# A change to a kernel

A Trainium2 kernel in Tile for eight cores. Each change is traced through the code before it is run; then its result is given, and at the end why.

## The inputs

From the reference program:

~~~python
D_MODEL = 1024
BATCH = 1
SEQ = 1024
DEPTH = 2
PLE_DIM = 256
HEAD_DIM = 128
A_HEADS = D_MODEL // HEAD_DIM
A_WIDTH = A_HEADS * HEAD_DIM
B_HEADS = D_MODEL // HEAD_DIM
B_WIDTH = B_HEADS * HEAD_DIM
MIX_HEADS = A_HEADS + B_HEADS
EVEN_WIDTH = A_WIDTH + B_WIDTH
EVEN_IN = 3 * A_WIDTH + 3 * B_WIDTH + 2 * B_HEADS + EVEN_WIDTH
LRU_WIDTH = 2 * D_MODEL
LRU_BLOCKS = 16
LRU_BLOCK = LRU_WIDTH // LRU_BLOCKS
LRU_C = 8.0
CONV_WIDTH = 4
CHUNK = 64
N_EVEN = (DEPTH + 1) // 2
N_ODD = DEPTH // 2
EPS = 1e-6
kernel_name = "hybrid_hgrn2_gdn_rglru_trunk"
~~~

The reference program's inputs, by name, type and shape, before any split over the cores:

~~~text
x: bfloat16 [1, 1024, 1024]
p: bfloat16 [2, 1, 1024, 256]
even_norm: bfloat16 [1, 1024]
even_w_in: bfloat16 [1, 1024, 8208]
hgrn_lb_logits: bfloat16 [1, 1024]
gdn_conv_w: bfloat16 [1, 4, 3072]
gdn_a_log: bfloat16 [1, 8]
gdn_dt_bias: bfloat16 [1, 8]
even_head_norm: bfloat16 [1, 2048]
even_w_out: bfloat16 [1, 2048, 1024]
odd_norm: bfloat16 [1, 1024]
odd_w_in: bfloat16 [1, 1024, 4096]
lru_conv_w: bfloat16 [1, 4, 2048]
lru_conv_b: bfloat16 [1, 2048]
lru_w_a: bfloat16 [1, 16, 128, 128]
lru_b_a: bfloat16 [1, 2048]
lru_w_x: bfloat16 [1, 16, 128, 128]
lru_b_x: bfloat16 [1, 2048]
lru_lambda: bfloat16 [1, 2048]
odd_w_out: bfloat16 [1, 2048, 1024]
ple_norm: bfloat16 [2, 1024]
ple_gate_w: bfloat16 [2, 1024, 1024]
ple_proj_w: bfloat16 [2, 256, 1024]
final_norm: bfloat16 [1024]
~~~

## The kernel

This version passes the check below.

~~~python
import contextlib
import concourse.bass as bass
from concourse import mybir
from concourse.kernels.custom_comms.operand import get_peer_info
from concourse.libnrt import PhysicalAddress, logical_to_physical_core_id
ALL = ("core_a", "core_b", "hbm")
F32 = mybir.dt.float32
BF = mybir.dt.bfloat16
AF = mybir.ActivationFunctionType
OP = mybir.AluOpType
GROUPS = [list(range(8))]
EPS = 1e-6
def input_shard_spec():
    return {
        "p": (None, None, ALL, None),
        "lru_conv_w": (None, None, ALL),
        "lru_conv_b": (None, ALL),
        "lru_w_a": (None, ALL, None, None),
        "lru_b_a": (None, ALL),
        "lru_w_x": (None, ALL, None, None),
        "lru_b_x": (None, ALL),
        "lru_lambda": (None, ALL),
        "gdn_a_log": (None, ALL),
        "gdn_dt_bias": (None, ALL),
    }
def kernel(tc, ins, outs):
    nc = tc.nc
    out = outs[0]
    PE, DVE, ACT, POOL, SP = nc.tensor, nc.vector, nc.scalar, nc.gpsimd, nc.sync
    with contextlib.ExitStack() as st:
        sb = st.enter_context(tc.sbuf_pool(name="sb", bufs=1))
        ps = st.enter_context(tc.psum_pool(name="ps", bufs=1))
        st.enter_context(nc.allow_non_contiguous_dma(reason="small columns"))
        ALIAS = dict(junkd="KlA", ta0="td0", aa0="td1", TH0="tdT0", ti0="tdT1", ta1="UW", aa1="KQ", TH1="ff", ti1="U", mu0="vk0", mu1="vk1", hh0="td0", hh1="UW", tm2="DT0",
                     sgo0="va", sgo1="AT", xc1="KlA", dlw="dgw", yR2="w2", x2="U", x3_1="td1", yR="ff",
                     gw="xall", wodd="w1", pw0="w2", pw1="sg", fnb="masks", xs="Q0", x2b="KS", xpT="zT2", xoT="LTs",
                     fo="AT", xc0="QP", tm0="KlA", tm1="X1", x3b="KS", pj0="td0", pj1="Q0", ip="td1", it="tdT0", xf="tdT1", geb="U", tho00="thb0", tho01="thb1", tho10="KS", tho11="TQ", xg="U")
        PSB = dict(pi=2, pg0=2, pg1=2, ph=2)
        turn = [0]
        def T(shape, dt, name, tag=None, bufs=None):
            tag = tag or name
            return sb.tile(shape, dt, name=name, tag=ALIAS.get(tag, tag), bufs=bufs)
        def P(tag, shape, dt=F32):
            if tag == "pg":
                turn[0] ^= 1
                tag = f"pg{turn[0]}"
            return ps.tile(shape, dt, name=tag, tag=tag, bufs=PSB[tag])
        pid = SP.partition_id()
        class Exchange:
            def __init__(self, dst, sems):
                self.es = contextlib.ExitStack()
                self.cc = self.es.enter_context(tc.collective(replica_groups=GROUPS, shared_outs=[dst], sems=sems))
                self.n = 0
            def send(self, dst, src, **pattern):
                sem = self.cc.sems[self.n]
                self.n += 1
                inc = self.cc.remote_dma_broadcast_einops(dst, src, remote_sem=sem, **pattern)
                return lambda: self.cc.wait_inc(sem, inc, acquire=[dst])
            def a2a(self, dst, src):
                self.send(dst, src, rearrange="R P S F -> S P R F")()
            def close(self):
                self.es.close()
        x = ins["x"]
        xall = T([128, 8, 1024], BF, "xall")
        wi = ins["even_w_in"]
        w1 = T([128, 8, 640], BF, "w1")
        w2 = T([128, 8, 386], BF, "w2")
        vA = T([20, 128], BF, "vA")
        vH = T([2, 128], BF, "vH")
        vB = T([38, 128], BF, "vB")
        def ldx(c):
            SP.dma_start(out=xall[:, c, :], in_=x[0, c * 128:(c + 1) * 128, :])
        def ldw(t, i, base, n=128, stride=128):
            SP.dma_start(out=t, in_=wi[0, :, bass.ds(pid * n + base, n)].rearrange("(k p) c -> p k c", p=128))
        adt = T([128, 2], BF, "adt")
        lamr = T([2, 128], BF, "lamr")
        ldx(0)
        SP.dma_start(out=vA[0:8, :], in_=ins["even_norm"][0, :].rearrange("(r c) -> r c", c=128))
        ldx(1)
        ldx(2)
        ldx(3)
        ldw(w1[:, :, 0:128], 0, 4096)
        for s in range(3):
            SP.dma_start(out=vA[8 + 4 * s:12 + 4 * s, :], in_=ins["gdn_conv_w"][0, :, bass.ds(pid * 128 + 1024 * s, 128)])
        for i, base in [(1, 3072), (2, 5120)]:
            ldw(w1[:, :, i * 128:(i + 1) * 128], i, base)
        for i, base in enumerate([6144, 6152]):
            ldw(w2[:, :, 384 + i:385 + i], i, base, n=1)
        SP.dma_start(out=adt[:, 0:1], in_=ins["gdn_a_log"][0:1, 0:1].broadcast_to([128, 1]))
        SP.dma_start(out=adt[:, 1:2], in_=ins["gdn_dt_bias"][0:1, 0:1].broadcast_to([128, 1]))
        SP.dma_start(out=lamr[:], in_=ins["lru_lambda"][0, :].rearrange("(r c) -> r c", c=128))
        for c in range(4, 8):
            ldx(c)
        for i, base in [(3, 1024), (4, 0)]:
            ldw(w1[:, :, i * 128:(i + 1) * 128], i, base)
        for i, base in enumerate([2048, 6160, 7184]):
            ldw(w2[:, :, i * 128:(i + 1) * 128], i, base)
        for i in range(2):
            SP.dma_start(out=vH[i:i + 1, :], in_=ins["even_head_norm"][0:1, bass.ds(pid * 128 + 1024 * i, 128)])
        SP.dma_start(out=vB[0:8, :], in_=ins["odd_norm"][0, :].rearrange("(r c) -> r c", c=128))
        for i in range(2):
            SP.dma_start(out=vB[8 + 8 * i:16 + 8 * i, :], in_=ins["ple_norm"][i, :].rearrange("(r c) -> r c", c=128))
        for b in range(2):
            SP.dma_start(out=vB[24 + 4 * b:28 + 4 * b, :], in_=ins["lru_conv_w"][0, :, b * 128:(b + 1) * 128])
        for i, n in enumerate(["lru_conv_b", "lru_b_a", "lru_b_x"]):
            SP.dma_start(out=vB[32 + 2 * i:34 + 2 * i, :], in_=ins[n][0, :].rearrange("(r c) -> r c", c=128))
        pt = [T([128, 256], BF, f"pt{i}") for i in range(2)]
        for i in range(2):
            SP.dma_start(out=pt[i][:], in_=ins["p"][i, 0, :, :])
        wl = T([128, 4, 128], BF, "wl")
        for i, n in enumerate(["lru_w_a", "lru_w_x"]):
            SP.dma_start(out=wl[:, 2 * i:2 * i + 2, :], in_=ins[n][0].rearrange("b i j -> i b j"))
        wout = T([128, 16, 1024], BF, "wout")
        for k in range(4):
            SP.dma_start(out=wout[:, 4 * k:4 * k + 4, :], in_=ins["even_w_out"][0, 512 * k:512 * k + 512, :].rearrange("(k p) c -> p k c", p=128))
        ident = T([128, 128], BF, "ident")
        nhalf = T([128, 16], F32, "nhalf")
        ones = T([128, 128], F32, "ones")
        tri = T([128, 128], F32, "tri")
        mneg = T([128, 128], BF, "mneg")
        POOL.memset(ones[:], 1.0)
        wz = T([128, 512], BF, "wz", tag="grep")
        DVE.memset(wz[:], 0.0)
        pz = P("ph", [128, 512])
        for i in range(18):
            PE.matmul(pz[:], wz[:, 0:128], wz[:], start=(i == 0), stop=(i == 17))
        POOL.memset(nhalf[:], -0.5)
        POOL.affine_select(ident[:], ones[:], [[-1, 128]], OP.is_equal, 0.0, base=0, channel_multiplier=1)
        identF = T([128, 128], F32, "identF")
        POOL.affine_select(identF[:], ones[:], [[-1, 128]], OP.is_equal, 0.0, base=0, channel_multiplier=1)
        zT = [T([128, 1027], BF, f"zT{s}") for s in range(3)]
        for s in range(3):
            POOL.memset(zT[s][:, 0:3], 0.0)
        POOL.affine_select(tri[:], ones[:], [[1, 128]], OP.is_ge, 0.0, base=0, channel_multiplier=-1)
        POOL.memset(mneg[:], 0.0)
        POOL.affine_select(mneg[:], mneg[:], [[1, 128]], OP.is_ge, -1e30, base=0, channel_multiplier=-1)
        masks = T([128, 7, 128], BF, "masks")
        geb = T([128, 8, 128], BF, "geb")
        def build_masks():
            ip = T([128, 128], mybir.dt.int32, "ip")
            it = T([128, 128], mybir.dt.int32, "it")
            xf = T([128, 128], F32, "xf")
            POOL.iota(ip[:], [[0, 128]], base=0, channel_multiplier=1)
            POOL.iota(it[:], [[1, 128]], base=0, channel_multiplier=0)
            DVE.tensor_tensor(ip[:], ip[:], it[:], OP.bitwise_xor)
            DVE.tensor_copy(xf[:], ip[:])
            DVE.tensor_tensor(xf[:], xf[:], tri[:], OP.mult)
            for l in range(8):
                DVE.tensor_scalar(geb[:, l, :], xf[:], float(1 << l), None, OP.is_ge)
            DVE.tensor_tensor(masks[:], geb[:, 0:7, :], geb[:, 1:8, :], OP.subtract)
            for l in range(1, 7):
                POOL.memset(Pm[l][:], 0.0)
        def bc4(ap):
            return ap.unsqueeze(1).broadcast_to([128, 4, 128])
        sp = T([128, 2], F32, "sp")
        lam = T([2, 128], F32, "lam")
        lt = T([2, 128], F32, "lt")
        vecA = T([128, 20], F32, "vecA")
        pv = P("ph", [128, 20], BF)
        PE.transpose(pv[:], vA[:], ident[0:20, 0:20])
        DVE.tensor_copy(vecA[:], pv[:])
        gE, cW, hN = vecA[:, 0:8], (lambda i: vecA[:, 8 + i:9 + i]), (lambda j: vecH[:, j:j + 1])
        vecH = T([128, 2], F32, "vecH")
        dgw = T([128, 12, 128], BF, "dgw")
        def build_dgw():
            for i in range(12):
                DVE.tensor_scalar(dgw[:, i, :], ident[:], cW(i), None, OP.mult)
        def gscale(t, g, n):
            for k in range(0, 8, 2):
                POOL.tensor_tensor(t[:, k:k + 2, :], t[:, k:k + 2, :], g[:, k:k + 2].unsqueeze(2).broadcast_to([128, 2, n]), OP.mult)
        xnT = T([128, 8, 1024], BF, "xnT", tag="xT")
        junk = T([128, 1024], BF, "junk")
        junkd = T([128, 1024], BF, "junkd")
        ss = T([128, 8], F32, "ss")
        rx = T([128, 8], F32, "rx")
        dg = [T([128, 128], BF, f"dg{i}") for i in range(2)]
        def square(c):
            if c == 1:
                DVE.scalar_tensor_tensor(junkd[:], xall[:, c, :], 1.0 / 1024, xall[:, c, :], OP.mult, OP.mult, accum_out=ss[:, c:c + 1])
            else:
                ACT.activation(junk[:], xall[:, c, :], AF.Square, scale=1.0 / 32, accum_out=ss[:, c:c + 1])
        def rstdx(c0):
            (POOL if c0 == 0 else DVE).tensor_scalar(rx[:, c0:c0 + 2], ss[:, c0:c0 + 2], EPS, None, OP.add)
            POOL.tensor_tensor(rx[:, c0:c0 + 2], rx[:, c0:c0 + 2], nhalf[:, 0:2], OP.pow)
        def normx(c):
            DVE.tensor_scalar(dg[c % 2][:], ident[:], rx[:, c:c + 1], None, OP.mult)
            for hh in range(2):
                pp = P("pg" if c < 4 else ("pg1", "ph")[hh], [128, 4, 128])
                for k in range(4):
                    kk = hh * 4 + k
                    PE.matmul(pp[:, k, :], xall[:, c, kk * 128:(kk + 1) * 128], dg[c % 2][:], start=True, stop=True)
                dst = xnT[:, hh * 4:hh * 4 + 4, c * 128:(c + 1) * 128]
                if hh == 0:
                    ACT.copy(dst, pp[:])
                else:
                    DVE.tensor_copy(dst, pp[:])
        Q0 = T([128, 1024], BF, "Q0")
        QP = T([128, 1024], BF, "QP")
        KS = T([128, 1024], BF, "KS")
        ff = T([128, 1024], F32, "ff")
        va = T([128, 8, 128], BF, "va")
        sg = T([128, 8, 256], BF, "sg")
        ba = T([128, 8, 2], F32, "ba")
        AT = T([128, 8, 128], BF, "AT")
        KlA = T([128, 8, 128], BF, "KlA")
        U = T([128, 8, 384], BF, "U")
        yT = T([128, 2, 8, 128], BF, "yT")
        totA = T([128, 8], F32, "totA")
        SA = [None] + [T([128, 128], F32, f"SA{c}", tag=f"SA{c % 2}") for c in range(1, 8)]
        SAb = [None] + [T([128, 128], BF, f"SAb{c}") for c in range(1, 8)]
        SBb = [None] + [T([128, 128], BF, f"SBb{c}") for c in range(1, 8)]
        LTs = T([128, 7, 4, 128], BF, "LTs0", tag="LTs")
        Pm = [None] + [T([128, 4, 128], BF, f"Pm{l}") for l in range(1, 7)]
        KQ = T([128, 8, 2, 128], BF, "KQ")
        UW = T([128, 8, 256], BF, "UW")
        TQ = T([128, 8, 2, 128], BF, "TQ")
        elb = T([128, 8], F32, "elb")
        nea = T([128, 1], F32, "nea")
        dtb = T([128, 1], F32, "dtb")
        def proj1(h, i):
            hs = slice(h * 512, (h + 1) * 512)
            pp = P("pi", [128, 512])
            for k in range(8):
                PE.matmul(pp[:], w1[:, k, i * 128:(i + 1) * 128], xnT[:, k, hs], start=(k == 0), stop=(k == 7))
            if i < 3:
                dst = zT[i][:, 3 + h * 512:3 + (h + 1) * 512]
                if i == 1:
                    DVE.tensor_copy(dst, pp[:])
                else:
                    ACT.copy(dst, pp[:])
            elif i == 3:
                th = T([128, 512], F32, f"thf{h}", tag="thb0")
                ACT.activation(th[:], pp[:], AF.Tanh, scale=0.5)
                if h == 0:
                    DVE.tensor_scalar(ff[:, hs], th[:], 0.5, 0.5, OP.mult, OP.add)
                    DVE.tensor_scalar(KS[:, hs], th[:], -0.5, 0.5, OP.mult, OP.add)
                else:
                    ACT.activation(ff[:, hs], th[:], AF.Copy, scale=0.5, bias=0.5)
                    ACT.activation(KS[:, hs], th[:], AF.Copy, scale=-0.5, bias=0.5)
            else:
                ACT.copy(Q0[:, hs], pp[:])
                DVE.tensor_tensor(QP[:, hs], pp[:], ff[:, hs], OP.mult)
        def proj_ba(h):
            pp = P("pi", [128, 4, 2])
            for i in range(4):
                c = 4 * h + i
                for k in range(8):
                    PE.matmul(pp[:, i, :], xnT[:, k, c * 128:(c + 1) * 128], w2[:, k, 384:386], start=(k == 0), stop=(k == 7))
            DVE.tensor_copy(ba[:, 4 * h:4 * h + 4, :], pp[:])
        def proj2(c):
            pp = P("pi", [128, 384])
            for k in range(8):
                PE.matmul(pp[:], xnT[:, k, c * 128:(c + 1) * 128], w2[:, k, 0:384], start=(k == 0), stop=(k == 7))
            ACT.copy(va[:, c, :], pp[:, 0:128])
            ACT.activation(thS[:, c, :], pp[:, 128:384], AF.Tanh, scale=0.5)
            ACT.copy(sg[:, c, :], pp[:, 128:384])
            DVE.scalar_tensor_tensor(sg[:, c, :], thS[:, c, :], 1.0, sg[:, c, :], OP.add, OP.mult)
        def hgrn(h):
            hs = slice(h * 512, (h + 1) * 512)
            c0 = 4 * h
            ATh = AT[:, c0:c0 + 4, :]
            cs = [slice((c0 + i) * 128, (c0 + i + 1) * 128) for i in range(4)]
            pp = P("ph", [128, 4, 128])
            for i in range(4):
                PE.matmul(pp[:, i, :], KS[:, cs[i]], Q0[:, cs[i]], start=True, stop=True)
            DVE.tensor_tensor(ATh, pp[:], bc4(ident[:]), OP.mult)
            tot = ff[:, hs]
            for l in range(7):
                b = 1 << l
                n = 512 // (2 * b)
                if l < 5:
                    half = lambda ap: ap.rearrange("p (m two b) -> p m two b", two=2, b=b)[:, :, 1, :]
                    pp = P("ph", [128, 4, 64])
                    for i in range(4):
                        PE.matmul(pp[:, i, :].rearrange("p (m b) -> p m b", b=b), KS[:, cs[i]], half(QP[:, cs[i]]), start=True, stop=True)
                    ml = half(masks[:, l, :]).bitcast(mybir.dt.uint16).unsqueeze(1).broadcast_to([128, 4, 64 // b, b])
                    DVE.copy_predicated(ATh.rearrange("p c (m two b) -> p c m two b", two=2, b=b)[:, :, :, 1, :], ml,
                                        pp[:].rearrange("p c (m b) -> p c m b", b=b))
                else:
                    pp = P("ph", [128, 4, 128])
                    for i in range(4):
                        o = (c0 + i) * 128
                        for j in range(0, 128, 2 * b):
                            PE.matmul(pp[j:j + b, i, 0:b], KS[:, o + j:o + j + b], QP[:, o + j + b:o + j + 2 * b], start=True, stop=True)
                    for j in range(0, 128, 2 * b):
                        ACT.copy(AT[j:j + b, c0:c0 + 4, j + b:j + 2 * b], pp[j:j + b, :, 0:b])
                t2 = tot.rearrange("p (n two) -> p n two", two=2)
                qv = QP[:, hs].rearrange("p (n two b) -> p n two b", two=2, b=b)[:, :, 1, :]
                kv = KS[:, hs].rearrange("p (n two b) -> p n two b", two=2, b=b)[:, :, 0, :]
                DVE.tensor_tensor(qv, qv, t2[:, :, 0:1].broadcast_to([128, n, b]), OP.mult)
                POOL.tensor_tensor(kv, kv, t2[:, :, 1:2].broadcast_to([128, n, b]), OP.mult)
                nt = T([128, n], F32, f"tot{h}_{l}", tag=f"tot{l}")[:] if l < 6 else totA[:, c0:c0 + 4]
                DVE.tensor_tensor(nt, t2[:, :, 0], t2[:, :, 1], OP.mult)
                tot = nt
                yield
            pb = P("ph", [128, 4, 128], BF)
            for i in range(4):
                PE.transpose(pb[:, i, :], KS[:, cs[i]], ident[:])
            ACT.copy(KlA[:, c0:c0 + 4, :], pb[:])
            yield
        beta = T([128, 8], F32, "beta")
        eg = T([128, 8], F32, "eg")
        el = T([128, 8], F32, "el")
        g = T([128, 8], F32, "g")
        gc = T([128, 16], F32, "gc")
        ngc = T([128, 8], F32, "ngc")
        sqs = [T([128, 2, 2, 2], F32, f"sq{h}") for h in range(2)]
        rks = [T([128, 2, 2, 2], F32, f"rk{h}") for h in range(2)]
        def decays():
            DVE.tensor_copy(dtb[:], adt[:, 1:2])
            hbeta = T([128, 8], F32, "hbeta")
            ACT.activation(hbeta[:], ba[:, :, 1], AF.Tanh, scale=0.5)
            DVE.tensor_scalar(beta[:], hbeta[:], 0.5, 0.5, OP.mult, OP.add)
            bz = T([128, 8], F32, "bz")
            DVE.tensor_scalar(bz[:], ba[:, :, 0], dtb[:], None, OP.add)
            lg = T([128, 8], F32, "lg")
            xt = T([128, 1], F32, "xt")
            ACT.activation(lg[:], bz[:], AF.Abs)
            ACT.activation(lg[:], lg[:], AF.Exp, scale=-1.0)
            m1 = T([2, 1], F32, "m1")
            POOL.tensor_scalar(m1[:], ba[0:2, 7, 0:1], 0.0, -1.0, OP.mult, OP.add)
            POOL.tensor_scalar(lam[:], lamr[:], m1[:], None, OP.mult)
            ACT.activation(lt[:], lam[:], AF.Abs)
            ACT.activation(lt[:], lt[:], AF.Exp, scale=-1.0)
            ACT.activation(lg[:], lg[:], AF.Ln, bias=1.0)
            ACT.activation(lt[:], lt[:], AF.Ln, bias=1.0)
            ACT.activation(xt[:], lg[:, 0:1], AF.Exp)
            sp8 = T([128, 8], F32, "sp8")
            DVE.scalar_tensor_tensor(sp8[:], bz[:], 0.0, lg[:], OP.max, OP.add)
            DVE.scalar_tensor_tensor(lam[:], lam[:], 0.0, lt[:], OP.max, OP.add)
            DVE.tensor_scalar(g[:], sp8[:], nea[:], -1.0, OP.mult, OP.mult)
            pg = P("ph", [128, 16])
            PE.matmul(pg[:, 0:8], tri[:], g[:], start=True, stop=True)
            PE.matmul(pg[:, 8:16], ones[:], g[:], start=True, stop=True)
            DVE.tensor_copy(gc[:], pg[:])
            DVE.tensor_scalar(ngc[:], gc[:, 0:8], -1.0, None, OP.mult)
            dl = T([128, 8], F32, "dl")
            DVE.tensor_tensor(dl[:], gc[:, 8:16], gc[:, 0:8], OP.subtract)
            ACT.activation(eg[:], gc[:, 0:8], AF.Exp)
            ACT.activation(el[:], dl[:], AF.Exp)
            ACT.activation(elb[:], gc[:, 8:16], AF.Exp)
        def conv(h):
            c0 = 4 * h
            G = f"pg{h}"
            sq, rk = sqs[h], rks[h]
            G = f"pg{h}"
            for i in range(4):
                c = c0 + i
                pp = P(G, [128, 384])
                for s in range(3):
                    wo = [4, 0, 8][s]
                    for j in range(4):
                        PE.matmul(pp[:, s * 128:(s + 1) * 128], zT[s][:, c * 128 + j:c * 128 + j + 128], dgw[:, wo + j, :],
                                  start=(j == 0), stop=(j == 3))
                th = T([128, 384], F32, f"thc{c}", tag="thc", bufs=2)
                ACT.activation(th[:], pp[:], AF.Tanh, scale=0.5)
                DVE.scalar_tensor_tensor(U[:, c, :], th[:], 1.0, pp[:], OP.add, OP.mult)
                for s in range(2):
                    ACT.activation(junk[:, (2 * h + s) * 128:(2 * h + s + 1) * 128], U[:, c, s * 128:(s + 1) * 128], AF.Square, accum_out=sq[:, i // 2, s, i % 2:i % 2 + 1])
                if i % 2:
                    q = i // 2
                    DVE.tensor_scalar(rk[:, q], sq[:, q], 4 * EPS, None, OP.add)
                    POOL.tensor_tensor(rk[:, q], rk[:, q], nhalf[:, 0:4].rearrange("p (a b) -> p a b", b=2), OP.pow)
        DTs = [T([128, 4, 128], BF, f"DT{h}") for h in range(2)]
        def decay_mask(h):
            c0 = 4 * h
            G = f"pg{h}"
            grep = T([128, 4, 128], F32, f"grep{h}", tag=("grep", "KlA")[h])
            DVE.tensor_copy(grep[:], g[:, c0:c0 + 4].unsqueeze(2).broadcast_to([128, 4, 128]))
            pB = P(G, [128, 4, 128])
            for i in range(4):
                PE.matmul(pB[:, i, :], grep[:, i, :], tri[:], start=True, stop=False)
                PE.matmul(pB[:, i, :], ident[:], mneg[:], start=False, stop=True)
            DT = DTs[h]
            for i in range(4):
                ACT.activation(DT[:, i, :], pB[:, i, :], AF.Exp, bias=ngc[:, c0 + i:c0 + i + 1])
        def gdn(h):
            c0 = 4 * h
            G = f"pg{h}"
            rk, DT = rks[h], DTs[h]
            td = T([128, 4, 4, 128], BF, f"td{h}")
            vk = T([128, 4, 2, 128], BF, f"vk{h}")
            tdT = T([128, 4, 4, 128], BF, f"tdT{h}")
            for i in range(4):
                c = c0 + i
                ACT.activation(td[:, i, 0, :], U[:, c, 0:128], AF.Copy, scale=rk[:, i // 2, 0, i % 2:i % 2 + 1])
                DVE.tensor_scalar(td[:, i, 1, :], td[:, i, 0, :], beta[:, c:c + 1], None, OP.mult)
                DVE.tensor_scalar(td[:, i, 2, :], U[:, c, 128:256], rk[:, i // 2, 1, i % 2:i % 2 + 1], 128.0 ** -0.5, OP.mult, OP.mult)
                DVE.tensor_scalar(td[:, i, 3, :], td[:, i, 2, :], eg[:, c:c + 1], None, OP.mult)
                pb = P(G, [128, 4, 128], BF)
                for j in range(4):
                    PE.transpose(pb[:, j, :], td[:, i, j, :], ident[:])
                ACT.copy(tdT[:, i, :, :], pb[:])
            yield
            pN = P(G, [128, 4, 128])
            pQ = P(G, [128, 4, 128])
            for i in range(4):
                PE.matmul(pN[:, i, :], tdT[:, i, 0, :], tdT[:, i, 1, :], start=True, stop=True)
            for i in range(4):
                PE.matmul(pQ[:, i, :], tdT[:, i, 0, :], tdT[:, i, 2, :], start=True, stop=True)
            NT = T([128, 4, 128], BF, f"NT{h}")
            DVE.tensor_tensor(NT[:], pN[:], DT[:], OP.mult)
            LT = LTs if h == 0 else LTs1
            X = T([128, 4, 128], BF, f"X{h}")
            XT = T([128, 4, 128], BF, f"XT{h}")
            lmask = lambda l: (DVE if l < 5 else POOL).tensor_tensor(LT[:, l, :, :], NT[:], bc4(masks[:, l, :]), OP.mult)
            lmask(0)
            DVE.tensor_tensor(KQ[:, c0:c0 + 4, 1, :], pQ[:], DT[:], OP.mult)
            EI = T([128, 4, 128], BF, f"EI{h}", tag=f"DT{h}")
            for i in range(4):
                c = c0 + i
                ACT.activation(KQ[:, c, 0, :], td[:, i, 0, :], AF.Copy, scale=el[:, c:c + 1])
                POOL.tensor_scalar(vk[:, i, 0, :], U[:, c, 256:384], beta[:, c:c + 1], 0.5, OP.mult, OP.mult)
                POOL.tensor_scalar(vk[:, i, 1, :], td[:, i, 1, :], eg[:, c:c + 1], -1.0, OP.mult, OP.mult)
                POOL.tensor_scalar(EI[:, i, :], ident[:], elb[:, c:c + 1], None, OP.mult)
            pP = P(G, [128, 4, 128])
            for i in range(4):
                PE.matmul(pP[:, i, :], LT[:, 0, i, :], ident[:], start=True, stop=True)
            DVE.scalar_tensor_tensor(X[:], pP[:], -1.0, bc4(ident[:]), OP.mult, OP.add)
            DVE.tensor_tensor(XT[:], bc4(ident[:]), LT[:, 0, :, :], OP.subtract)
            lmask(1)
            lmask(2)
            yield
            fl = lambda ap: ap.rearrange("p a b -> p (a b)")
            for l in range(1, 7):
                b = 1 << l
                ev_ = lambda ap: ap.rearrange("p (m two b) -> p m two b", two=2, b=b)[:, :, 0, :]
                od_ = lambda ap: ap.rearrange("p (m two b) -> p m two b", two=2, b=b)[:, :, 1, :]
                cb = lambda ap: ap.rearrange("p (m b) -> p m b", b=b)
                pP = P(G, [128, 4, 64])
                for i in range(4):
                    PE.matmul(cb(pP[:, i, :]), LT[:, l, i, :], ev_(X[:, i, :]), start=True, stop=True)
                ACT.mul(ev_(fl(Pm[l][:])), cb(fl(pP[:])), -1.0)
                if l < 6:
                    pX = P(G, [128, 4, 64])
                    for i in range(4):
                        PE.matmul(cb(pX[:, i, :]), XT[:, i, :], ev_(Pm[l][:, i, :]), start=True, stop=True)
                    DVE.tensor_tensor(ev_(fl(X[:])), ev_(fl(X[:])), cb(fl(pX[:])), OP.add)
                pX = P(G, [128, 4, 64])
                for i in range(4):
                    PE.matmul(cb(pX[:, i, :]), ident[:], od_(XT[:, i, :]), start=True, stop=False)
                    PE.matmul(cb(pX[:, i, :]), Pm[l][:, i, :], od_(XT[:, i, :]), start=False, stop=True)
                ACT.copy(od_(fl(XT[:])), cb(fl(pX[:])))
                if l < 5:
                    lmask(l + 2)
                yield
            pu, pw_ = {}, {}
            for q in range(2):
                c = c0 + 2 * q
                pu[q] = P(G, [128, 2, 256])
                for i in range(2):
                    PE.matmul(pu[q][:, i, :], XT[:, 2 * q + i, :], vk[:, 2 * q + i, :, :].rearrange("p a b -> p (a b)"), start=True, stop=True)
                ACT.copy(UW[:, c:c + 2, :], pu[q][:])
            for q in range(2):
                c = c0 + 2 * q
                pw_[q] = P(G, [128, 2, 2, 128])
                for i in range(2):
                    for j, add in enumerate([EI[:, 2 * q + i, :], tdT[:, 2 * q + i, 3, :]]):
                        PE.matmul(pw_[q][:, i, j, :], ident[:], add, start=True, stop=False)
                        PE.matmul(pw_[q][:, i, j, :], UW[:, c + i, 128:256], KQ[:, c + i, j, :], start=False, stop=True)
                (ACT.copy if q == 0 else DVE.tensor_copy)(TQ[:, c:c + 2, :, :], pw_[q][:])
            yield
        oss = T([128, 4, 4], F32, "oss")
        ors = T([128, 4, 4], F32, "ors")
        def stateA(h):
            pA = P(f"pg{h}", [128, 4, 128])
            for i in range(4):
                c = 4 * h + i
                if c < 7:
                    PE.matmul(pA[:, i, :], KlA[:, c, :], va[:, c, :], start=True, stop=True)
            for i in range(4):
                c = 4 * h + i
                if c == 0:
                    DVE.tensor_copy(SA[1][:], pA[:, 0, :])
                elif c < 7:
                    DVE.scalar_tensor_tensor(SA[c + 1][:], SA[c][:], totA[:, c:c + 1], pA[:, i, :], OP.mult, OP.add)
                if c < 7:
                    (ACT.copy if h else POOL.tensor_copy)(SAb[c + 1][:], SA[c + 1][:])
        def stateB(c):
            if c >= 7:
                return
            pS = P(f"pg{c // 4}", [128, 128])
            PE.matmul(pS[:], KQ[:, c, 0, :], UW[:, c, 0:128], start=True, stop=(c == 0))
            if c > 0:
                PE.matmul(pS[:], TQ[:, c, 0, :], SBb[c][:], start=False, stop=True)
            ACT.copy(SBb[c + 1][:], pS[:])
        def out_head(h, j):
            return out_tail(h, j, out_read(h, j))
        def out_read(h, j):
            c0 = 4 * h
            G = "ph" if (h, j) == (1, 0) else f"pg{h}"
            po = P(G, [128, 4, 128])
            for i in range(4):
                c = c0 + i
                cs = slice(c * 128, (c + 1) * 128)
                if j == 0:
                    PE.matmul(po[:, i, :], AT[:, c, :], va[:, c, :], start=True, stop=(c == 0))
                    if c > 0:
                        PE.matmul(po[:, i, :], QP[:, cs], SAb[c][:], start=False, stop=True)
                else:
                    PE.matmul(po[:, i, :], KQ[:, c, 1, :], UW[:, c, 0:128], start=True, stop=(c == 0))
                    if c > 0:
                        PE.matmul(po[:, i, :], TQ[:, c, 1, :], SBb[c][:], start=False, stop=True)
            q = 2 * h + j
            for i in range(4):
              with tc.high_priority(offset=100 if q == 2 else 0):
                ACT.activation(junk[:, (4 + q) * 128:(5 + q) * 128], po[:, i, :], AF.Square, scale=2 * 128.0 ** -0.5, accum_out=oss[:, q, i:i + 1])
            POOL.tensor_scalar(ors[:, q, :], oss[:, q, :], 4.0 * EPS, None, OP.add)
            POOL.tensor_tensor(ors[:, q, :], ors[:, q, :], nhalf[:, 0:4], OP.pow)
            return po
        def out_tail(h, j, po):
            c0 = 4 * h
            q = 2 * h + j
            G = "ph" if (h, j) == (1, 0) else f"pg{h}"
            y = T([128, 4, 128], BF, f"y{q}", tag="y", bufs=2)
            for i in range(4):
                DVE.scalar_tensor_tensor(y[:, i, :], po[:, i, :], ors[:, q, i:i + 1], sg[:, c0 + i, j * 128:(j + 1) * 128], OP.mult, OP.mult)
            pb = P(G, [128, 4, 128], BF)
            for i in range(4):
                PE.transpose(pb[:, i, :], y[:, i, :], ident[:])
            if q == 3:
                DVE.tensor_scalar(yT[:, j, c0:c0 + 4, :], pb[:], hN(j), None, OP.mult)
            else:
                ACT.activation(yT[:, j, c0:c0 + 4, :], pb[:], AF.Copy, scale=hN(j))
            return y[:].rearrange("p a b -> p (a b)")
        def warm(n, src, tag="ph"):
            pd = P(tag, [128, 512])
            for i in range(n):
                PE.matmul(pd[:], ident[:], src, start=(i == 0), stop=(i == n - 1))
        for c in range(4):
            square(c)
            if c % 2:
                rstdx(c - 1)
        for c in range(4):
            normx(c)
        for c in range(4, 8):
            square(c)
            if c % 2:
                rstdx(c - 1)
        for i in range(3):
            t = w1[:, :, i * 128:(i + 1) * 128]
            if i == 2:
                gscale(t, gE, 128)
            else:
                for k in range(8):
                    DVE.tensor_scalar(w1[:, k, i * 128:(i + 1) * 128], w1[:, k, i * 128:(i + 1) * 128], gE[:, k:k + 1], None, OP.mult)
        build_dgw()
        DVE.tensor_tensor(w2[:, :, 384:386], w2[:, :, 384:386], gE.unsqueeze(2).broadcast_to([128, 8, 2]), OP.mult)
        ACT.activation(nea[:], adt[:, 0:1], AF.Exp)
        vecB = T([128, 38], F32, "vecB")
        gO, gP = vecB[:, 0:8], [vecB[:, 8:16], vecB[:, 16:24]]
        def lam_pre():
            pv = P("ph", [128, 38], BF)
            PE.transpose(pv[:], vB[:], ident[0:38, 0:38])
            DVE.tensor_copy(vecB[:], pv[:])
            pv = P("ph", [128, 2], BF)
            PE.transpose(pv[:], vH[:], ident[0:2, 0:2])
            DVE.tensor_copy(vecH[:], pv[:])
            ps_ = P("ph", [128, 2])
            PE.matmul(ps_[:], lam[:], identF[0:2, 0:2], start=True, stop=True)
            DVE.tensor_copy(sp[:], ps_[:])
        def interleave(*gens):
            live = list(gens)
            while live:
                for g in list(live):
                    if next(g, 1) == 1:
                        live.remove(g)
        def seq(*steps):
            for st_ in steps:
                if callable(st_):
                    st_()
                    yield
                else:
                    yield from st_
        for i in range(3):
            proj1(0, i)
        build_masks()
        def tailB(h):
            for c in range(4 * h, 4 * h + 4):
                stateB(c)
            yield
        def run(*gens):
            for g in gens:
                for _ in g:
                    pass
        COLS = [(0, 512), (512, 768), (768, 1024)]
        def open_acc(tags):
            return [P(t, [128, b - a]) for t, (a, b) in zip(tags, COLS)]
        def resid_part(resid, idt, pps):
            for q, (a, b) in enumerate(COLS):
                PE.matmul(pps[q][:], idt[:], resid[:, a:b], start=True, stop=False)
        def out_part(j, last, lhs, wrow, wo, pps):
            for q, (a, b) in enumerate(COLS):
                for r in range(8):
                    PE.matmul(pps[q][:], lhs[:, j, r, :], wo[:, wrow(j, r), a:b], start=False, stop=(last and r == 7))
                yield
        for c in range(4, 8):
            normx(c)
        aux = T([128, 8192], BF, "aux", tag="xall")
        LTs1 = aux[:, 0:3584].rearrange("p (l c t) -> p l c t", l=7, c=4)
        thS = aux[:, 3584:5632].rearrange("p (c n) -> p c n", c=8)
        conv(0)
        proj_ba(0)
        proj_ba(1)
        with tc.high_priority(offset=300):
            decays()
        decay_mask(0)
        for i in range(3):
            proj1(1, i)
        run(gdn(0))
        decay_mask(1)
        lam_pre()
        pT_ = [T([128, 2, 128], BF, f"pT{i}") for i in range(2)]
        for i in range(2):
            pb = P("ph", [128, 2, 128], BF)
            for k in range(2):
                PE.transpose(pb[:, k, :], pt[i][:, k * 128:(k + 1) * 128], ident[:])
            DVE.tensor_copy(pT_[i][:], pb[:])
        conv(1)
        run(gdn(1))
        gscale(w1[:, :, 384:512], gE, 128)
        gscale(w1[:, :, 512:640], gE, 128)
        for k in range(8):
            DVE.tensor_scalar(w2[:, k, 0:384], w2[:, k, 0:384], gE[:, k:k + 1], None, OP.mult)
        for h in range(2):
            with tc.high_priority(offset=(250, 150)[h]):
                for i in (3, 4):
                    proj1(h, i)
            if h == 0:
                with tc.high_priority(offset=60):
                    run(hgrn(0))
        run(tailB(0), tailB(1), hgrn(1))
        for c in range(4):
            proj2(c)
        stateA(0)
        out_head(0, 1)
        po0 = out_read(0, 0)
        po3 = out_read(1, 1)
        for c in range(4, 8):
            proj2(c)
        pw = [T([128, 2, 1024], BF, f"pw{i}") for i in range(2)]
        SP.dma_start(out=pw[0][:], in_=ins["ple_proj_w"][0].rearrange("(k p) c -> p k c", p=128))
        def pjcalc(li, tag, scale=0.5):
            pjs = T([128, 1024], BF, f"pj{li}")
            for n in range(2):
                ns = slice(n * 512, (n + 1) * 512)
                pj = P(tag, [128, 512])
                for k in range(2):
                    PE.matmul(pj[:], pT_[li][:, k, :], pw[li][:, k, ns], start=(k == 0), stop=(k == 1))
                (ACT.mul if n == 0 or li == 1 else (lambda o, i, m: DVE.tensor_scalar(o, i, m, None, OP.mult)))(pjs[:, ns], pj[:], scale)
            return pjs
        stateA(1)
        y3 = out_tail(1, 1, po3)
        out_tail(0, 0, po0)
        yR = T([128, 2, 8, 128], BF, "yR")
        ex1 = Exchange(yR[:], 2)
        ex1.a2a(yR[:, 1], yT[:, 1])
        warm(4, thS[:, 6:8, :].rearrange("p a b -> p (a b)"), "pi")
        wrow1 = lambda j, r: 8 * j + r
        xs = T([128, 1024], BF, "xs")
        SP.dma_start(out=xs[:], in_=x[0, bass.ds(pid * 128, 128), :])
        out_head(1, 0)
        hsc = T([128, 1], F32, "hsc")
        POOL.tensor_scalar(hsc[:], oss[:, 2, 3:4], 0.0, 0.5, OP.mult, OP.add)
        pj0 = pjcalc(0, "pi", hsc[:])
        pps1 = open_acc(["pi", "pi", "pg0"])
        resid_part(xs, ident, pps1)
        warm(4, y3, "pg1")
        ex1.a2a(yR[:, 0], yT[:, 0])
        run(out_part(1, False, yR, wrow1, wout, pps1))
        ex1.close()
        gw = T([128, 8, 1024], BF, "gw0", tag="gw")
        wodd = T([128, 8, 512], BF, "wodd")
        for i in range(2):
            SP.dma_start(out=wodd[:, :, i * 256:(i + 1) * 256],
                         in_=ins["odd_w_in"][0, :, bass.ds(pid * 256 + 2048 * i, 256)].rearrange("(k p) c -> p k c", p=128))
        fnb = T([128, 1024], BF, "fnb")
        SP.dma_start(out=fnb[:], in_=ins["final_norm"].rearrange("(o c) -> o c", o=1).broadcast_to([128, 1024]))
        for k in range(2):
            POOL.tensor_copy(gw[0:1, 4 * k, 0:1], yT[0:1, 0, 7, 0:1])
            SP.dma_start(out=gw[:, 4 * k:4 * k + 4, :], in_=ins["ple_gate_w"][0, 512 * k:512 * k + 512, :].rearrange("(k p) c -> p k c", p=128))
        POOL.tensor_copy(pw[1][0:1, 0, 0:1], yT[0:1, 0, 7, 0:1])
        SP.dma_start(out=pw[1][:], in_=ins["ple_proj_w"][1].rearrange("(k p) c -> p k c", p=128))
        c4 = T([128, 2], F32, "c4")
        DVE.tensor_scalar(c4[:], sp[:], -4.0, None, OP.mult)
        c4n = T([128, 2], F32, "c4n")
        DVE.tensor_scalar(c4n[:], sp[:], 4.0, None, OP.mult)
        hb = T([128, 4], F32, "hb")
        DVE.tensor_scalar(hb[:], vecB[:, 34:38], 0.5, None, OP.mult)
        dlw = T([128, 8, 128], BF, "dlw")
        for i in range(8):
            DVE.tensor_scalar(dlw[:, i, :], ident[:], vecB[:, 24 + i:25 + i], None, OP.mult)
        for k in range(8):
            DVE.tensor_scalar(wodd[:, k, :], wodd[:, k, :], gO[:, k:k + 1], None, OP.mult)
        def ple(li, part1, pps, gw_, pjs):
            x2b = T([128, 1024], BF, f"x2b_{li}", tag="x2b")
            xpT = T([128, 8, 128], BF, f"xpT{li}", tag="xpT")
            x3 = T([128, 1024], F32, f"x3_{li}")
            s_ = T([128, 12], F32, f"s2_{li}")
            pgs = open_acc(["pg0", "pg1", "pg1"])
            KS_ = [range(0, 4), range(4, 6), range(6, 8)]
            def gate(kq, qs=range(3)):
                for q in qs:
                    a, b = COLS[q]
                    for k in KS_[kq]:
                        PE.matmul(pgs[q][:], xpT[:, k, :], gw_[:, k, a:b], start=(k == 0), stop=(k == 7))
            def transp(q):
                ks = KS_[q]
                n = len(ks)
                pb = P("ph", [128, n, 128], BF)
                for i, k in enumerate(ks):
                    PE.transpose(pb[:, i, :], x2b[:, k * 128:(k + 1) * 128], ident[:])
                DVE.tensor_tensor(xpT[:, ks[0]:ks[0] + n, :], pb[:], gP[li][:, ks[0]:ks[0] + n].unsqueeze(2).broadcast_to([128, n, 128]), OP.mult)
            for q, (a, b) in enumerate(COLS):
                if q == 2:
                    transp(0)
                next(part1)
                if q == 2:
                    transp(1)
                    gate(0)
                (DVE.tensor_copy if q == 1 else ACT.copy)(x2b[:, a:b], pps[q][:])
                if q == 2:
                    transp(2)
                    for i in range(3):
                        gate(1, [i])
                        gate(2, [i])
                ACT.activation(junk[:, a:b], pps[q][:], AF.Square, scale=1.0 / 16, accum_out=s_[:, q:q + 1])
            DVE.tensor_scalar(s_[:, 3:4], s_[:, 0:1], s_[:, 1:2], 4.0 * EPS, OP.add, OP.add)
            DVE.tensor_tensor(s_[:, 4:5], s_[:, 3:4], s_[:, 2:3], OP.add)
            POOL.tensor_tensor(s_[:, 5:6], s_[:, 4:5], nhalf[:, 0:1], OP.pow)
            for q, (a, b) in enumerate(COLS):
                th = T([128, b - a], F32, f"thp{li}{q}", tag=f"thb{q}")
                ACT.activation(th[:], pgs[q][:], AF.Tanh, scale=s_[:, 5:6])
                tm = T([128, b - a], F32, f"tm{li}{q}", tag=f"tm{q}")
                DVE.scalar_tensor_tensor(tm[:], th[:], 1.0, pjs[:, a:b], OP.add, OP.mult)
                DVE.tensor_tensor(x3[:, a:b], tm[:], pps[q][:], OP.add)
                ACT.activation(junk[:, a:b], x3[:, a:b], AF.Square, scale=1.0 / 32, accum_out=s_[:, 6 + q:7 + q])
            return x3, s_
        def rstd(s_):
            DVE.tensor_scalar(s_[:, 9:10], s_[:, 6:7], s_[:, 7:8], EPS, OP.add, OP.add)
            DVE.tensor_tensor(s_[:, 10:11], s_[:, 9:10], s_[:, 8:9], OP.add)
            POOL.tensor_tensor(s_[:, 11:12], s_[:, 10:11], nhalf[:, 0:1], OP.pow)
            return s_[:, 11:12]
        x3, s3 = ple(0, out_part(0, True, yR, wrow1, wout, pps1), pps1, gw, pj0)
        x3b = T([128, 1024], BF, "x3b")
        for a, b in COLS:
            POOL.tensor_copy(x3b[:, a:b], x3[:, a:b])
        r3 = rstd(s3)
        warm(6, x3b[:, 0:512])
        DVE.tensor_scalar(dg[0][:], ident[:], r3, None, OP.mult)
        xoT = T([128, 8, 128], BF, "xoT")
        for n in range(2):
            pp = P("pg", [128, 4, 128])
            for k in range(4):
                kk = 4 * n + k
                PE.matmul(pp[:, k, :], x3b[:, kk * 128:(kk + 1) * 128], dg[0][:], start=True, stop=True)
            (ACT.copy if n == 0 else DVE.tensor_copy)(xoT[:, 4 * n:4 * n + 4, :], pp[:])
        ev = T([128, 2, 8, 512], BF, "ev", tag="xT")
        ex2 = Exchange(ev[:], 2)
        waits = [ex2.send(ev[:, n], xoT[:, 4 * n:4 * n + 4, :].rearrange("p k t -> p (k t)"), repeat="R P F -> S P R F") for n in range(2)]
        for w_ in waits:
            w_()
        ex2.close()
        warm(9, xoT[:, 0:4, :].rearrange("p a b -> p (a b)"))
        wout2 = T([128, 16, 1024], BF, "wout2", tag="wout")
        gw2 = T([128, 8, 1024], BF, "gw2", tag="gw")
        for k in range(4):
            POOL.tensor_copy(wout2[0:1, 4 * k, 0:1], ev[0:1, 1, 7, 0:1])
            SP.dma_start(out=wout2[:, 4 * k:4 * k + 4, :], in_=ins["odd_w_out"][0, 512 * k:512 * k + 512, :].rearrange("(k p) c -> p k c", p=128))
        for k in range(2):
            POOL.tensor_copy(gw2[0:1, 4 * k, 0:1], ev[0:1, 1, 7, 0:1])
            SP.dma_start(out=gw2[:, 4 * k:4 * k + 4, :], in_=ins["ple_gate_w"][1, 512 * k:512 * k + 512, :].rearrange("(k p) c -> p k c", p=128))
        zo = [T([128, 1027], BF, f"zo{b}", tag=f"zT{b}") for b in range(2)]
        y2T = T([128, 2, 8, 128], BF, "y2T", tag="yT")
        for b in range(2):
            POOL.memset(zo[b][:, 0:3], 0.0)
        L = []
        for b in range(2):
            d = {}
            for nm, dt_ in [("xc", BF), ("ta", F32), ("aa", F32), ("TH", F32), ("ti", BF), ("mu", BF), ("hh", BF), ("sgo", BF)]:
                d[nm] = T([128, 1024], dt_, f"{nm}_{b}", tag=f"{nm}{b}")
            L.append(d)
        def mm_odd(pp, col, h, ks):
            for k in ks:
                PE.matmul(pp[:].rearrange("p (r t) -> p r t", r=4), wodd[:, k, col:col + 128],
                          ev[:, k // 4, 4 * h:4 * h + 4, (k % 4) * 128:(k % 4 + 1) * 128], start=(k == 0), stop=(k == 7))
        xbp = {}
        units = [(0, 0), (0, 1), (1, 0), (1, 1)]
        for u in units:
            xbp[u] = P("pi" if u[0] == 0 else "ph", [128, 512])
        for b, h in units[:3]:
            mm_odd(xbp[b, h], b * 128, h, range(4))
        yR2 = T([128, 2, 8, 128], BF, "yR2")
        ex3 = Exchange(yR2[:], 2)
        for b in range(2):
            xc, ta, aa, TH, ti, sgo = (L[b][k] for k in ("xc", "ta", "aa", "TH", "ti", "sgo"))
            for h in range(2):
                hs = slice(h * 512, (h + 1) * 512)
                mm_odd(xbp[b, h], b * 128, h, range(4 if (b, h) != (1, 1) else 0, 8))
                first = b == 0 and h == 0
                (ACT.copy if first else DVE.tensor_copy)(zo[b][:, 3 + h * 512:3 + (h + 1) * 512], xbp[b, h][:])
                pc = P("pg", [128, 512])
                for j in range(4):
                    PE.matmul(pc[:], dlw[:, 4 * b + j, :], zo[b][:, h * 512 + j:h * 512 + j + 512], start=(j == 0), stop=(j == 3))
                if first:
                    ACT.activation(xc[:, hs], pc[:], AF.Identity, bias=vecB[:, 32 + b:33 + b])
                else:
                    DVE.tensor_scalar(xc[:, hs], pc[:], vecB[:, 32 + b:33 + b], None, OP.add)
                pa = P("pg", [128, 512])
                PE.matmul(pa[:], wl[:, b, :], xc[:, hs], start=True, stop=True)
                ACT.activation(pa[:], pa[:], AF.Tanh, scale=0.5, bias=hb[:, b:b + 1])
                px = P("pg", [128, 512])
                PE.matmul(px[:], wl[:, 2 + b, :], xc[:, hs], start=True, stop=True)
                ACT.activation(aa[:, hs], pa[:], AF.Exp, scale=c4[:, b:b + 1], bias=c4[:, b:b + 1])
                ACT.activation(TH[:, hs], pa[:], AF.Tanh, scale=c4n[:, b:b + 1], bias=c4n[:, b:b + 1])
                ACT.activation(ti[:, hs], px[:], AF.Tanh, scale=0.5, bias=hb[:, 2 + b:3 + b])
                (POOL if b == 0 else DVE).tensor_tensor(ta[:, hs], aa[:, hs], aa[:, hs], OP.mult)
                DVE.scalar_tensor_tensor(TH[:, hs], ta[:, hs], 1.0, TH[:, hs], OP.add, OP.mult)
                DVE.scalar_tensor_tensor(ti[:, hs], ti[:, hs], 1.0, xc[:, hs], OP.add, OP.mult)
        def gate_odd(b, h, scale=0.5):
            sgo = L[b]["sgo"]
            hs = slice(h * 512, (h + 1) * 512)
            pg = P("pi" if b == 0 else "ph", [128, 512])
            mm_odd(pg, 256 + b * 128, h, range(8))
            th = T([128, 512], F32, f"tho{b}{h}")
            ACT.activation(th[:], pg[:], AF.Tanh, scale=scale)
            DVE.scalar_tensor_tensor(sgo[:, hs], th[:], 1.0, pg[:], OP.add, OP.mult)
        gate_odd(0, 0)
        gate_odd(0, 1)
        s16 = T([128, 1], F32, "s16")
        DVE.tensor_scalar(s16[:], L[1]["aa"][:, 1023:1024], 0.0, 1.0 / 16, OP.mult, OP.add)
        for b in range(2):
            for hs in ([slice(0, 512), slice(512, 1024)] if b == 0 else [slice(0, 1024)]):
                ACT.activation(L[b]["mu"][:, hs], L[b]["TH"][:, hs], AF.Sqrt, scale=s16[:])
        for b in range(2):
            aa, ti, mu, hh, sgo = (L[b][k] for k in ("aa", "ti", "mu", "hh", "sgo"))
            DVE.memset(mu[:, 0:1], 0.25)
            for hs in ([slice(0, 512), slice(512, 1024)] if b == 0 else [slice(0, 1024)]):
                DVE.tensor_tensor(ti[:, hs], ti[:, hs], mu[:, hs], OP.mult)
            DVE.tensor_tensor_scan(hh[:], aa[:], ti[:], 0.0, OP.mult, OP.add)
            if b == 0:
                h05 = T([128, 1], F32, "h05")
                POOL.tensor_scalar(h05[:], L[1]["mu"][:, 1023:1024], 0.0, 0.5, OP.mult, OP.add)
                gate_odd(1, 0, h05[:])
                gate_odd(1, 1, h05[:])
            for h in range(2):
                hs = slice(h * 512, (h + 1) * 512)
                (POOL if b == 0 and h == 0 else DVE).tensor_tensor(y2T[:, b, 4 * h:4 * h + 4], hh[:, hs].rearrange("p (c t) -> p c t", c=4),
                                                                   sgo[:, hs].rearrange("p (c t) -> p c t", c=4), OP.mult)
            ex3.a2a(yR2[:, b], y2T[:, b])
        ex3.close()
        pj1 = pjcalc(1, "pg")
        warm(8, L[0]["hh"][:, 0:512], "pg1")
        pps2 = open_acc(["pi", "pi", "pg0"])
        wrow2 = lambda j, r: 2 * r + j
        resid_part(x3, identF, pps2)
        run(out_part(0, False, yR2, wrow2, wout2, pps2))
        x5, s5 = ple(1, out_part(1, True, yR2, wrow2, wout2, pps2), pps2, gw2, pj1)
        xg = T([128, 1024], F32, "xg")
        for q, (a, b) in enumerate(COLS):
            (DVE if q == 2 else POOL).tensor_tensor(xg[:, a:b], x5[:, a:b], fnb[:, a:b], OP.mult)
        r5 = rstd(s5)
        fo = T([128, 1024], BF, "fo")
        ACT.activation(fo[:, 0:512], xg[:, 0:512], AF.Copy, scale=r5)
        DVE.tensor_scalar(fo[:, 512:1024], xg[:, 512:1024], r5, None, OP.mult)
        fe = T([128, 28, 256], BF, "fe", tag="xT")
        POOL.tensor_copy(fe[0:1, 0, 0:1], yR2[0:1, 0, 0, 0:1])
        POOL.memset(fe[:], 0.0)
        half = fe[:, 16:28, :].rearrange("p (r h) c -> p r (h c)", h=2)
        parts = [(fe[:, 0:4, :], [1]), (fe[:, 4:10, :], range(2, 8)), (fe[:, 10:16, :], range(2, 8)), (fe[:, 16:28, :], range(2, 8))]
        with tc.collective(replica_groups=GROUPS, shared_outs=[fe[:]], sems=4) as cc:
            for arm in tc.SwitchCoreId([mybir.EngineType.Pool], n=512):
                rank = arm.logical % 8
                node = arm.node_id_4
                at = lambda r: PhysicalAddress.from_phys(logical_to_physical_core_id(arm.logical - rank + r, node), node_id=node)
                if rank == 0:
                    cc.wait_entry_barrier(synchronizes=[fe[:]])
                    for sem, (dst, ranks) in zip(cc.sems, parts):
                        n = sum(bin(get_peer_info(at(r), arm.pa).peer_dma_mask).count("1") for r in ranks)
                        cc.wait_inc(sem, n, acquire=[dst])
                else:
                    to = get_peer_info(arm.pa, at(0))
                    def put(sem, dst, src):
                        cc.remote_dma(dst, src, remote_sem=sem, pid=to.peer_pid, routing_id=to.peer_routing_id, dma_engine_mask=to.peer_dma_mask)
                    if rank == 1:
                        put(cc.sems[0], fe[:, 0:4, :], fo[:].rearrange("p (h c) -> p h c", h=4))
                    else:
                        put(cc.sems[1], fe[:, 2 + rank, :], fo[:, 0:256])
                        put(cc.sems[2], fe[:, 8 + rank, :], fo[:, 256:512])
                        put(cc.sems[3], half[:, rank - 2, :], fo[:, 512:1024])
        SP.dma_start(out=out[0, 0:128, :], in_=fo[:])
        SP.dma_start(out=out[0, 128:256, :].rearrange("p (h c) -> p h c", h=4), in_=fe[:, 0:4, :])
        for src, c0, w, n in [(fe[:, 4:10, :], 0, 256, 3), (fe[:, 10:16, :], 256, 256, 3), (half, 512, 512, 2)]:
            for r in range(0, 6, n):
                SP.dma_start(out=out[0, 256 + 128 * r:256 + 128 * (r + n), c0:c0 + w].rearrange("(r p) c -> p r c", p=128), in_=src[:, r:r + n, :])
~~~

## The check

Each version is built for the chip and then run in the instruction-level simulator with its race detector on. The run must end, and the outputs must be finite and agree with the reference within bounds. A version can fail by a data race, a semaphore race, a deadlock, NaN or inf, wrong values, a read of memory that it has not written, or a refusal by the build. The simulator fills memory that was never written with NaN and refuses most reads of bytes that still belong to an earlier tile. Tile gives a tile its slot at its first write; tiles of one tag take their slots in the order in which the code first writes them, while other ready work may be reordered; a deadlock over slots is found when the kernel is built. The race detector takes semaphore waits and drains, with what follows from them, as order. Queue order serves between TensorE's matmuls and transposes, except in the row-tile case below; on another engine it does not order a compute instruction's write after an earlier compute instruction's read, whatever the distance. It also counts as data races, when nothing orders them, two engines on one PSUM bank and 32-partition quadrant, reads included; two matmuls from different row tiles of one tiling mode into one bank and quadrant; and two Pool instructions in which different Q7 cores both read or both write the same 16 partitions, the cores being counted from each operand's start partition. A wait on an engine's compute instruction covers its earlier compute instructions. Most reads of SBUF or PSUM bytes last written under another tensor's name are refused, padding included.

## Change 1, to the kernel above

~~~diff
--- before.py
+++ after.py
@@ -824,7 +824,11 @@
             mm_odd(pg, 256 + b * 128, h, range(8))
             th = T([128, 512], F32, f"tho{b}{h}")
             ACT.activation(th[:], pg[:], AF.Tanh, scale=scale)
-            DVE.scalar_tensor_tensor(sgo[:, hs], th[:], 1.0, pg[:], OP.add, OP.mult)
+            if (b, h) == (1, 0):
+                POOL.tensor_tensor(th[:], th[:], pg[:], OP.mult)
+                POOL.tensor_tensor(sgo[:, hs], th[:], pg[:], OP.add)
+            else:
+                DVE.scalar_tensor_tensor(sgo[:, hs], th[:], 1.0, pg[:], OP.add, OP.mult)
         gate_odd(0, 0)
         gate_odd(0, 1)
         s16 = T([128, 1], F32, "s16")
~~~

### Trace

1. The diff has one hunk, inside `gate_odd`. For `(b, h) == (1, 0)` the single `DVE.scalar_tensor_tensor(sgo[:, hs], th[:], 1.0, pg[:], OP.add, OP.mult)` becomes two Pool instructions: `POOL.tensor_tensor(th[:], th[:], pg[:], OP.mult)` and `POOL.tensor_tensor(sgo[:, hs], th[:], pg[:], OP.add)`. The buffers touched are `th` (name `tho10`, aliased to slot `KS`, [128, 512] F32), `sgo` of `L[1]` (tag `sgo1`, aliased to `AT`, [128, 1024] BF), and `pg`. No semaphore, pool tag, shape or index changes. The other three calls keep the DVE line.

2. Which calls take the new arm? The calls are `gate_odd(0, 0)`, `gate_odd(0, 1)`, then, inside the loop at `b == 0`, `gate_odd(1, 0, h05[:])` and `gate_odd(1, 1, h05[:])`. The condition is a Python comparison of the two integer arguments, so at build time exactly one call, the third, emits the Pool pair. The arm is reached on every build; it is not dead code.

3. Is the arithmetic the same? The old result is (th + 1) * pg. The new one is th * pg, stored in F32 `th`, and then + pg, which is th*pg + pg. The two are equal up to rounding, with the final rounding to bf16 as before. Values are no source of failure.

4. In which memory do the operands live? `th` is made by `T(...)`, which calls `sb.tile`, so it is in SBUF. `sgo` is likewise in SBUF. `pg` comes from `pg = P("pi" if b == 0 else "ph", [128, 512])`, and `P` returns `ps.tile(...)` from `st.enter_context(tc.psum_pool(name="ps", bufs=1))`. For b = 1 the tag is `ph`, 512 F32 columns, which is one full 2 KiB bank in PSUM. `mm_odd(pg, 256 + b * 128, h, range(8))` writes it with TensorE, which has no other target.

5. May Pool read that operand? The Trainium skill's page on PSUM states that GpSimd can neither read nor write PSUM, and that any GpSimd operation with a PSUM operand fails the compiler back end's verifier ("GPSIMD Instructions cannot access PSUM"). Both new instructions name `pg[:]` as their second input, so both break the rule. The instruction is issued on `POOL`, which is `nc.gpsimd`, not on an engine-agnostic handle, so no engine choice can route it elsewhere.

6. Does the passing code contain a Pool read of PSUM that would suggest otherwise? `gscale` works on `w1` slices in SBUF. In `stateA`, `(ACT.copy if h else POOL.tensor_copy)(SAb[c + 1][:], SA[c + 1][:])` reads `SA`, an SBUF tile, while the PSUM operand `pA` is read by DVE. In `gdn`, `lmask` on POOL takes `NT`, `masks` and `LT`, all in SBUF; `vk` and `EI` are made from `U`, `td` and `ident`. In `out_read` the Pool lines take `oss`, `ors` and `nhalf`. The late `POOL ... xg` takes `x5` and `fnb`. Every Pool compute operand in the printed kernel is in SBUF, and `pg` here is the first from PSUM.

7. Is the in-place write `th = th * pg` a hazard on Pool? Output and first input coincide element for element at the same F32 width, so nothing is read after being overwritten. The second instruction reads the partitions that the same Q7 core wrote, and Tile tracks `th` as a dependency in any case. This point closes through the tracked dependency on `th`.

8. Slot questions. `tho10` takes slot `KS` at its ACT write as before; `ph` has two buffers and the release of `pg` now waits on Pool rather than DVE. The consumer, the `y2T` multiply for b = 1, reads `sgo[:, hs]` afterwards through a tracked dependency. No later Pool instruction must precede this one in a way that forms a cycle: the Pool line `h05` is written before it and feeds `th` through `scale`, and the `y2T` Pool multiply for b = 0, h = 0 depends on `hh` and `sgo` of unit 0 only.

9. Weighing. The only fault is the PSUM operand on GpSimd, which does not depend on any schedule and is met when the instruction is checked, before any simulation. Values, slots and ordering would otherwise hold. The forecast is that the build refuses the kernel at `POOL.tensor_tensor(th[:], th[:], pg[:], OP.mult)`.

Verdict before the run: the build refuses it (chance of passing: 2 in 100).

### Result

The version was refused by the build.

~~~text
ValueError: I-2227 (InstTensorTensor): ins[1], tensor 'ph_2216', is in PSUM, which the Pool engine (nc.gpsimd) cannot read or write, and the compiler refuses it. Issue this instruction on nc.vector or nc.scalar, or give it a tensor in SBUF
~~~

## Trying a fix

Step 5 found this fault: ins[1] of the refused InstTensorTensor I-2227, the 'ph_2216' of the message, is `pg[:]` in the `(1, 0)` arm. The second Pool line has the same operand. A repair that keeps both lines on Pool must give them an SBUF copy, made by another engine; `sgo[:, hs]` can hold it.

~~~diff
--- before.py
+++ after.py
@@ -826,6 +826,7 @@
             ACT.activation(th[:], pg[:], AF.Tanh, scale=scale)
             if (b, h) == (1, 0):
-                POOL.tensor_tensor(th[:], th[:], pg[:], OP.mult)
-                POOL.tensor_tensor(sgo[:, hs], th[:], pg[:], OP.add)
+                ACT.copy(sgo[:, hs], pg[:])
+                POOL.tensor_tensor(th[:], th[:], sgo[:, hs], OP.mult)
+                POOL.tensor_tensor(sgo[:, hs], th[:], sgo[:, hs], OP.add)
             else:
                 DVE.scalar_tensor_tensor(sgo[:, hs], th[:], 1.0, pg[:], OP.add, OP.mult)
~~~

Both Pool lines now read only SBUF, and ScalarE alone reads `pg`. No tile is added: `sgo` gets its slot `AT` at the same place, now from `ACT.copy`, and `fo` still follows it. The in-place add coincides element for element, and the waits between the engines are tracked. The new risk is the rounding of `pg` to bf16 before the product, which `proj2` already accepts for `sg`. A second hidden fault is unlikely. Chance of passing: 93 in 100.

The patched version passed the check.

The run confirms that an SBUF copy made by ScalarE removes the refusal and that the in-place `sgo` passes; nothing was run on a chip. The patch cures the fault. Both Pool lines stay, so the change is kept. The copy is needed only because the two lines stay on Pool: as the message says, issuing them on `nc.vector` would also meet the rule, but that would take the move back. It costs one more ScalarE instruction, and `pg` is rounded to bf16 before the multiply and add. `DVE.tensor_copy` could make the same copy, at the price of a VectorE instruction.

## Why change 1 failed

The deciding rule is that GpSimd has no PSUM access; it comes from the Trainium skill's page on PSUM, which step 5 cites. It depends on no schedule or value. Before the change, the replaced line, which also reads `pg[:]`, was protected by its engine: it ran on VectorE, which may take one tensor input from PSUM, and its other tensor operands, `th` and `sgo`, were in SBUF.

On a chip. The build refuses this version, so no program exists and nothing reaches a chip.

The trace in hindsight. The forecast was right. Step 5 decided it, applied to a `pg` that step 4 had placed in PSUM through `ps.tile`; both steps hold. The result settles that the operand is refused while building. It does not settle which Pool line was met first, since both have `pg[:]` as second input; step 9 named the multiply, which is likely as it is written first. The values, slots and ordering of steps 3, 7 and 8 were not run in the failing version. The patched version keeps the two-line arithmetic and the in-place `th`, now fed by a bf16 copy held in `sgo[:, hs]`, and passed.

To carry over. When an instruction is moved to Pool, trace each operand, read or written, to the pool that made its tile: an input in PSUM must first be copied to SBUF by ScalarE or VectorE, and the output must be in SBUF.
